# Rescheduling of the seven-product (Strassen–Winograd) feed-forward blocks and of the opening load order

A Trainium2 kernel in Tile, reviewed for correctness before it was run.

## The reference

~~~python
import math
import jax, jax.numpy as jnp
from jax import lax
import numpy as np
D_MODEL = 1024
BATCH = 1
SEQ = 256
DEPTH = 2
D_FF = 2816
EPS = 1e-6
Q_BLOCK = 128
NEG_INF = -1e30
MLA_HEADS = 8
MLA_NOPE_DIM = 64
MLA_ROPE_DIM = 32
MLA_V_DIM = 64
MLA_Q_RANK = 256
MLA_KV_RANK = 128
ROPE_BASE = 10000.0
DIFF_HEADS = 8
DIFF_HEAD_DIM = 32
POOL_WINDOWS = (2, 4, 8, 16)
POOL_GROUP = 128
POOL_WIDTH = POOL_GROUP * len(POOL_WINDOWS)
N_BRANCH = 3
BRANCH_WIDTH = 512
DIFF_QK = DIFF_HEADS * 2 * DIFF_HEAD_DIM
DIFF_V = DIFF_HEADS * 2 * DIFF_HEAD_DIM
GATE_WIDTH = N_BRANCH * D_MODEL
IN_SPLITS = (MLA_Q_RANK, MLA_KV_RANK, MLA_ROPE_DIM, DIFF_QK, DIFF_QK, DIFF_V, POOL_WIDTH, GATE_WIDTH)
IN_WIDTH = sum(IN_SPLITS)
kernel_name = "hybrid_mla_diffattn_pool_macaron"
def rmsnorm(x, g):
    xf = x.astype(jnp.float32)
    y = xf * lax.rsqrt(jnp.mean(xf * xf, axis=-1, keepdims=True) + EPS)
    return (y * g.astype(jnp.float32)).astype(x.dtype)
def swiglu(x, w_gate, w_up, w_down):
    return (jax.nn.silu(x @ w_gate) * (x @ w_up)) @ w_down
def rope(x, pos):
    half = x.shape[-1] // 2
    inv_freq = ROPE_BASE ** (-jnp.arange(half, dtype=jnp.float32) / half)
    ang = pos.astype(jnp.float32)[:, :, None, None] * inv_freq
    cos, sin = jnp.cos(ang), jnp.sin(ang)
    xf = x.astype(jnp.float32)
    x1, x2 = xf[..., :half], xf[..., half:]
    return jnp.concatenate([x1 * cos - x2 * sin, x2 * cos + x1 * sin], axis=-1).astype(x.dtype)
def sweep_query_blocks(fn, *qs):
    b, s = qs[0].shape[:2]
    nb = s // Q_BLOCK
    blocked = tuple(jnp.moveaxis(q.reshape((b, nb, Q_BLOCK) + q.shape[2:]), 1, 0) for q in qs)
    starts = jnp.arange(nb, dtype=jnp.int32) * Q_BLOCK
    out = lax.map(lambda a: fn(a[0], *a[1]), (starts, blocked))
    out = jnp.moveaxis(out, 0, 1)
    return out.reshape((b, s) + out.shape[3:])
def causal_mask(start, s):
    q_idx = start + jnp.arange(Q_BLOCK, dtype=jnp.int32)
    k_idx = jnp.arange(s, dtype=jnp.int32)
    return k_idx[None, :] <= q_idx[:, None]
def mla_mixer(c_q, c_kv, k_rope_raw, pos, q_norm, w_uq, kv_norm, w_ukv):
    b, s, _ = c_q.shape
    q = (rmsnorm(c_q, q_norm) @ w_uq).reshape(b, s, MLA_HEADS, MLA_NOPE_DIM + MLA_ROPE_DIM)
    q_nope, q_rope = q[..., :MLA_NOPE_DIM], rope(q[..., MLA_NOPE_DIM:], pos)
    kv = (rmsnorm(c_kv, kv_norm) @ w_ukv).reshape(b, s, MLA_HEADS, MLA_NOPE_DIM + MLA_V_DIM)
    k_nope, v = kv[..., :MLA_NOPE_DIM], kv[..., MLA_NOPE_DIM:]
    k_rope = rope(k_rope_raw[:, :, None, :], pos)[:, :, 0]
    scale = (MLA_NOPE_DIM + MLA_ROPE_DIM) ** -0.5
    def block(start, qn, qr):
        sc = jnp.einsum('bqhd,bkhd->bhqk', qn, k_nope) + jnp.einsum('bqhd,bkd->bhqk', qr, k_rope)
        sc = jnp.where(causal_mask(start, s), sc.astype(jnp.float32) * scale, NEG_INF)
        p = jax.nn.softmax(sc, axis=-1).astype(v.dtype)
        return jnp.einsum('bhqk,bkhd->bqhd', p, v)
    o = sweep_query_blocks(block, q_nope, q_rope)
    return o.reshape(b, s, MLA_HEADS * MLA_V_DIM)
def diff_mixer(q, k, v, pos, lq1, lk1, lq2, lk2, subln, lambda_init):
    b, s, _ = q.shape
    q = q.reshape(b, s, DIFF_HEADS, 2, DIFF_HEAD_DIM)
    k = k.reshape(b, s, DIFF_HEADS, 2, DIFF_HEAD_DIM)
    v = v.reshape(b, s, DIFF_HEADS, 2 * DIFF_HEAD_DIM)
    f32 = jnp.float32
    lam = (jnp.exp(jnp.sum(lq1.astype(f32) * lk1.astype(f32)))
           - jnp.exp(jnp.sum(lq2.astype(f32) * lk2.astype(f32))) + lambda_init)
    slopes = jnp.exp2(-8.0 * jnp.arange(1, DIFF_HEADS + 1, dtype=f32) / DIFF_HEADS)
    scale = DIFF_HEAD_DIM ** -0.5
    def block(start, qb, pb):
        sc = jnp.einsum('bqhmd,bkhmd->bmhqk', qb, k).astype(f32) * scale
        dist = jnp.abs(pb[:, :, None] - pos[:, None, :]).astype(f32)
        sc = sc - slopes[None, None, :, None, None] * dist[:, None, None]
        sc = jnp.where(causal_mask(start, s), sc, NEG_INF)
        p = jax.nn.softmax(sc, axis=-1)
        a = (p[:, 0] - lam * p[:, 1]).astype(v.dtype)
        return jnp.einsum('bhqk,bkhd->bqhd', a, v)
    o = sweep_query_blocks(block, q, pos)
    o = rmsnorm(o, subln) * (1.0 - lambda_init)
    return o.reshape(b, s, DIFF_HEADS * 2 * DIFF_HEAD_DIM)
def pool_mixer(p, pool_w, pool_b, pool_scale):
    b, s, _ = p.shape
    pf = p.astype(jnp.float32)
    cs = jnp.cumsum(pf, axis=1)
    t = jnp.arange(s, dtype=jnp.int32)
    outs = []
    for g, w in enumerate(POOL_WINDOWS):
        sl = slice(g * POOL_GROUP, (g + 1) * POOL_GROUP)
        c = cs[..., sl]
        prev = jnp.pad(c, ((0, 0), (w, 0), (0, 0)))[:, :s]
        cnt = jnp.minimum(t + 1, w).astype(jnp.float32)[None, :, None]
        outs.append((c - prev) / cnt - pf[..., sl])
    pooled = jnp.stack(outs, axis=2).astype(p.dtype)
    y = jnp.einsum('bsgc,gcd->bsgd', pooled, pool_w) + pool_b
    return y.reshape(b, s, POOL_WIDTH) * pool_scale
def setup_inputs(seed: int = 0) -> dict:
    key = jax.random.key(seed)
    ks = iter(jax.random.split(key, 40))
    f32 = jnp.float32
    def dense(shape, fan_in):
        return jax.random.normal(next(ks), shape, f32) * fan_in ** -0.5
    def gain(shape):
        return 1.0 + 0.02 * jax.random.normal(next(ks), shape, f32)
    x = jax.random.normal(next(ks), (BATCH, SEQ, D_MODEL), f32)
    offset = jax.random.randint(next(ks), (BATCH, 1), 0, 1024, dtype=jnp.int32)
    positions = (jnp.arange(SEQ, dtype=jnp.int32)[None, :] + offset).astype(jnp.int32)
    return {
        "x": x,
        "positions": positions,
        "ffn1_norm": gain((DEPTH, D_MODEL)),
        "ffn1_w_gate": dense((DEPTH, D_MODEL, D_FF), D_MODEL),
        "ffn1_w_up": dense((DEPTH, D_MODEL, D_FF), D_MODEL),
        "ffn1_w_down": dense((DEPTH, D_FF, D_MODEL), D_FF),
        "mix_norm": gain((DEPTH, D_MODEL)),
        "w_in": dense((DEPTH, D_MODEL, IN_WIDTH), D_MODEL),
        "mla_q_norm": gain((DEPTH, MLA_Q_RANK)),
        "mla_w_uq": dense((DEPTH, MLA_Q_RANK, MLA_HEADS * (MLA_NOPE_DIM + MLA_ROPE_DIM)), MLA_Q_RANK),
        "mla_kv_norm": gain((DEPTH, MLA_KV_RANK)),
        "mla_w_ukv": dense((DEPTH, MLA_KV_RANK, MLA_HEADS * (MLA_NOPE_DIM + MLA_V_DIM)), MLA_KV_RANK),
        "diff_lambda_q1": 0.1 * jax.random.normal(next(ks), (DEPTH, DIFF_HEAD_DIM), f32),
        "diff_lambda_k1": 0.1 * jax.random.normal(next(ks), (DEPTH, DIFF_HEAD_DIM), f32),
        "diff_lambda_q2": 0.1 * jax.random.normal(next(ks), (DEPTH, DIFF_HEAD_DIM), f32),
        "diff_lambda_k2": 0.1 * jax.random.normal(next(ks), (DEPTH, DIFF_HEAD_DIM), f32),
        "diff_subln": gain((DEPTH, 2 * DIFF_HEAD_DIM)),
        "pool_w": dense((DEPTH, len(POOL_WINDOWS), POOL_GROUP, POOL_GROUP), POOL_GROUP),
        "pool_b": 0.01 * jax.random.normal(next(ks), (DEPTH, len(POOL_WINDOWS), POOL_GROUP), f32),
        "pool_scale": 1.0 + 0.05 * jax.random.normal(next(ks), (DEPTH, POOL_WIDTH), f32),
        "w_branch": dense((DEPTH, N_BRANCH, BRANCH_WIDTH, D_MODEL), BRANCH_WIDTH),
        "w_out": dense((DEPTH, D_MODEL, D_MODEL), D_MODEL),
        "ffn2_norm": gain((DEPTH, D_MODEL)),
        "ffn2_w_gate": dense((DEPTH, D_MODEL, D_FF), D_MODEL),
        "ffn2_w_up": dense((DEPTH, D_MODEL, D_FF), D_MODEL),
        "ffn2_w_down": dense((DEPTH, D_FF, D_MODEL), D_FF),
        "final_norm": gain((D_MODEL,)),
    }
def reference(x, positions, ffn1_norm, ffn1_w_gate, ffn1_w_up, ffn1_w_down, mix_norm, w_in,
              mla_q_norm, mla_w_uq, mla_kv_norm, mla_w_ukv,
              diff_lambda_q1, diff_lambda_k1, diff_lambda_q2, diff_lambda_k2, diff_subln,
              pool_w, pool_b, pool_scale, w_branch, w_out,
              ffn2_norm, ffn2_w_gate, ffn2_w_up, ffn2_w_down, final_norm):
    b, s, d = x.shape
    split_idx = [int(v) for v in np.cumsum(IN_SPLITS)[:-1]]
    h = x
    for l in range(DEPTH):
        h = h + 0.5 * swiglu(rmsnorm(h, ffn1_norm[l]), ffn1_w_gate[l], ffn1_w_up[l], ffn1_w_down[l])
        u = rmsnorm(h, mix_norm[l])
        z = u @ w_in[l]
        c_q, c_kv, k_rope, dq, dk, dv, p_in, z_gate = jnp.split(z, split_idx, axis=-1)
        y_mla = mla_mixer(c_q, c_kv, k_rope, positions,
                          mla_q_norm[l], mla_w_uq[l], mla_kv_norm[l], mla_w_ukv[l])
        lambda_init = 0.8 - 0.6 * math.exp(-0.3 * l)
        y_diff = diff_mixer(dq, dk, dv, positions, diff_lambda_q1[l], diff_lambda_k1[l],
                            diff_lambda_q2[l], diff_lambda_k2[l], diff_subln[l], lambda_init)
        y_pool = pool_mixer(p_in, pool_w[l], pool_b[l], pool_scale[l])
        branches = jnp.stack([y_mla, y_diff, y_pool], axis=2)
        branches = jnp.einsum('bsnc,ncd->bsnd', branches, w_branch[l])
        gates = jax.nn.sigmoid(z_gate.reshape(b, s, N_BRANCH, d))
        merged = jnp.sum(gates * branches, axis=2)
        h = h + merged @ w_out[l]
        h = h + 0.5 * swiglu(rmsnorm(h, ffn2_norm[l]), ffn2_w_gate[l], ffn2_w_up[l], ffn2_w_down[l])
    return rmsnorm(h, final_norm)
_drawn_inputs = setup_inputs
def setup_inputs(seed=0):
    import zlib
    import numpy as np
    out = dict(_drawn_inputs(seed))
    spreads = {}
    factors = {'ffn1_norm': 4.339,
     'mix_norm': 2.69,
     'mla_q_norm': 8.0,
     'mla_kv_norm': 8.0,
     'diff_lambda_q2': 2.763,
     'diff_subln': 5.545,
     'pool_b': 8.0,
     'ffn2_norm': 5.885,
     'final_norm': 2.796}
    for name, (base, spread) in spreads.items():
        noise = np.random.default_rng([zlib.crc32(name.encode()), seed]).standard_normal(out[name].shape)
        drawn = base * np.exp(spread * noise) if base else spread * noise
        out[name] = __import__('jax').numpy.asarray(drawn.astype(out[name].dtype))
    for name, factor in factors.items():
        out[name] = (out[name] * factor).astype(out[name].dtype)
    return out
~~~

## The kernel before

This version passed the check below.

Parts that the change does not touch are left out, as marked.

~~~python
import math
from contextlib import ExitStack
import numpy as np
import concourse.bass as bass
import concourse.tile as tile
from concourse import mybir
from concourse.masks import make_identity
from concourse._compat import with_exitstack
F32 = mybir.dt.float32
F32R = mybir.dt.float32r
I32 = mybir.dt.int32
BF16 = mybir.dt.bfloat16
AF = mybir.ActivationFunctionType
ALU = mybir.AluOpType
AX = mybir.AxisListType
P = 128
D = 1024
S = 256
DEPTH = 2
DFF = 2816
EPS = 1e-6
KD = D // P
KF = DFF // P
NH = 8
ROPE_HALF = 16
MLA_SCALE = 96.0 ** -0.5
DIFF_SCALE = 32.0 ** -0.5
NEG = -1e30
def sevens(layer, pre):
    return (2048,) if (layer, pre) == (0, "ffn1") else (1024, 2048)
C_CQ, C_DQ, C_DK, C_DV, C_P, C_G = 0, 416, 928, 1440, 1952, 2464
SM_F1, SM_MX, SM_F2, SM_QN, SM_KVN, SM_SUB, SM_PB, SM_PS, SM_N = 0, 8, 16, 24, 26, 27, 28, 32, 36
SM_INV = SM_N * DEPTH
SM_RC = SM_INV + ROPE_HALF
SM_DS = SM_RC + 64
SM_SL = SM_DS + 4
SM_W = SM_SL + NH
def plan():
    tiles = []
    def add(name, layer, k, nk, c, nc_):
        tiles.append((name, layer, k, nk, c, nc_))
    def ffn(layer, pre):
        for c in range(0, 2 * DFF, 1024):
            blocks = range(c, min(c + 1024, 2 * DFF), 512)
            order = [(b, k) for k in (0, 4) for b in blocks] if c == 0 else [(b, k) for b in blocks for k in (0, 4)]
            if c // 2 in sevens(layer, pre):
                order = [(c, 0), (c + 512, 0), (c + 512, 4), (c, 4)]
            for b, k in order:
                add(f"{pre}_gu", layer, k, 4, b, 512)
        for half in range(2):
            for k in range(0, KF, 4):
                add(f"{pre}_w_down", layer, k, min(4, KF - k), half * 512, 512)
    for l in range(DEPTH):
        ffn(l, "ffn1")
# ... lines 55 to 73 left out
        ffn(l, "ffn2")
    return tiles
@with_exitstack
def trunk(ctx, tc, x, xt, positions, wall, small, lamrow, fnorm, out):
# ... lines 78 to 82 left out
    const = ctx.enter_context(tc.tile_pool(name="const", bufs=1))
    wp = ctx.enter_context(tc.tile_pool(name="wp", bufs=3))
    s8 = ctx.enter_context(tc.tile_pool(name="s8", bufs=1))
    tp = ctx.enter_context(tc.tile_pool(name="tp", bufs=2))
    sp = ctx.enter_context(tc.tile_pool(name="sp", bufs=4))
    pa = ctx.enter_context(tc.tile_pool(name="pa", bufs=4, space=bass.MemoryType.PSUM))
    pt = ctx.enter_context(tc.tile_pool(name="pt", bufs=3, space=bass.MemoryType.PSUM))
    po = ctx.enter_context(tc.tile_pool(name="po", bufs=1, space=bass.MemoryType.PSUM))
    def acc():
        return pa.tile([P, 512], F32, tag="acc", name="acc")
    def trp():
        return pt.tile([P, 512], F32, tag="tr", name="tr")
    def big(shape, dt, name):
        return s8.tile(shape, dt, tag="s8", name=name, bufs=7)
    def big2(shape, dt, name):
        return s8.tile(shape, dt, tag="y", name=name, bufs=3)
    h = const.tile([P, 2, D], F32, name="h")
    ident = const.tile([P, P], F32, name="ident")
    sm = const.tile([P, SM_W], F32, name="sm")
    mhalf = const.tile([P, 16], F32, name="mhalf")
    nc.scalar.dma_start(out=sm, in_=small)
    xT = s8.tile([P, KD, S], F32, tag="s8", name="xT", bufs=7)
    idle = const.tile([P, 256], BF16, name="idle")
    nc.vector.memset(idle, 0.0)
    ps_idle = trp()
    def idling(n):
        for i in range(n):
            nc.tensor.matmul(ps_idle[:, :256], lhsT=idle[:, :P], rhs=idle, start=True, stop=True)
    idling(24)
    make_identity(nc, ident)
    nc.vector.memset(mhalf, -0.5)
    def col(l, at, n=1):
        return sm[:, l * SM_N + at:l * SM_N + at + n]
    def wsrc(spec):
        _, _, _, nk, _, n = spec
        return wall[offs[spec]:offs[spec] + P * nk * n].rearrange("(p k n) -> p k n", p=P, k=nk)
    RAWS = 5
    latest = [None]
    def wraw(spec):
        latest[0] = spec
        raw = wp.tile([P, spec[3], spec[5]], F32, tag="raw", name="raw", bufs=RAWS)
        nc.sync.dma_start(out=raw, in_=wsrc(spec))
        return raw
    opening = []
    order_of = {t: i for i, t in enumerate(plan())}
    pending_splits = {}
    def wsplit(spec):
        if spec not in pending_splits:
            pending_splits[spec] = wsplit_now(spec)
        return pending_splits.pop(spec)
    def ahead():
        i = order_of[latest[0]] + 1
        if i < len(order_of):
            spec = plan()[i]
            pending_splits[spec] = wsplit_now(spec)
    def wsplit_now(spec):
        latest[0] = spec
        _, _, _, nk, _, n = spec
        raw = wp.tile([P, nk, n], F32, tag="raw", name="raw", bufs=RAWS)
        hi = wp.tile([P, nk, n], F32R, tag="hi", name="hi")
        lo = wp.tile([P, nk, n], F32R, tag="lo", name="lo")
        first = offs[spec] < 6 * P * 2048
        fl = lambda a: a.rearrange("p k n -> p (k n)")
        rawf, hif, lof = fl(raw), fl(hi), fl(lo)
        def split(ks):
            nc.scalar.copy(out=hif[:, ks], in_=rawf[:, ks])
            nc.vector.tensor_tensor(out=lof[:, ks], in0=rawf[:, ks], in1=hif[:, ks].bitcast(F32), op=ALU.subtract)
        if first:
            for k in range(nk):
                nc.sync.dma_start(out=raw[:, k], in_=wsrc(spec)[:, k])
                split(slice(k * n, (k + 1) * n))
                if opening:
                    opening.pop(0)()
            return hi, lo
        nc.sync.dma_start(out=raw, in_=wsrc(spec))
        step = nk * n // (1 if spec[0].startswith("ffn") else 2)
        for k in range(0, nk * n, step):
            split(slice(k, k + step))
        return hi, lo
    def mm3(ps, lh, ll, rh, rl, start, stop):
        nc.tensor.matmul(ps, lhsT=lh, rhs=rh, start=start, stop=False)
        nc.tensor.matmul(ps, lhsT=lh, rhs=rl, start=False, stop=False)
        nc.tensor.matmul(ps, lhsT=ll, rhs=rh, start=False, stop=stop)
    flat = lambda a: a.rearrange("p k n -> p (k n)")
    def parts(x):
        hi = wp.tile([P, 4, 512], F32R, tag="hi", name="hi")
        lo = wp.tile([P, 4, 512], F32R, tag="lo", name="lo")
        nc.scalar.copy(out=flat(hi), in_=flat(x))
        nc.vector.tensor_tensor(out=flat(lo), in0=flat(x), in1=flat(hi).bitcast(F32), op=ALU.subtract)
        return hi, lo
    class Seven:
        def __init__(self, xh, xl):
            self.xh, self.xl = xh, xl
            self.sh = None
        def stream(self, uh, ul):
            uf = big2([P, KD, S], F32, "uf")
            f = lambda a: a.rearrange("p k s -> p (k s)")
            nc.vector.tensor_tensor(out=f(uf), in0=f(uh).bitcast(F32), in1=f(ul).bitcast(F32), op=ALU.add)
            sf = big2([P, 4, 4, P], F32, "sf")
            a = lambda i, j: uf[:, 4 * j:4 * j + 4, i * P:(i + 1) * P]
            for dst, x, y, op in ((0, a(1, 0), a(1, 1), ALU.add), (1, sf[:, 0], a(0, 0), ALU.subtract),
                                  (2, a(0, 0), a(1, 0), ALU.subtract), (3, a(0, 1), sf[:, 1], ALU.subtract)):
                nc.vector.tensor_tensor(out=sf[:, dst], in0=x, in1=y, op=op)
            self.sh = big([P, 4, 4, P], F32R, "sh")
            self.sl = big([P, 4, 4, P], F32R, "sl")
            g = lambda x: x.rearrange("p s k q -> p (s k q)")
            nc.scalar.copy(out=g(self.sh), in_=g(sf))
            nc.vector.tensor_tensor(out=g(self.sl), in0=g(sf), in1=g(self.sh).bitcast(F32), op=ALU.subtract)
        def sums(self, specs):
            s11, s12, s22, self.s21 = specs
            self.b12, self.b11, self.b22 = wraw(s12), wraw(s11), wraw(s22)
            self.t1 = big2([P, 4, 512], F32, "t1")
            self.t2 = big([P, 4, 512], F32, "t2")
            sub = lambda o, x, y: nc.vector.tensor_tensor(out=flat(o), in0=flat(x), in1=flat(y), op=ALU.subtract)
            sub(self.t1, self.b12, self.b11)
            sub(self.t2, self.b22, self.t1)
            sub(self.b12, self.b22, self.b12)
            self.p1 = parts(self.b11)
        def more(self):
            self.b21 = wraw(self.s21)
            self.p5 = parts(self.t1)
        def product(self, ps, s, w, onto=False):
            for k in range(4):
                if isinstance(s, tuple):
                    tk = slice(s[0] * P, (s[0] + 1) * P)
                    xh, xl = self.xh(4 * s[1] + k)[:, tk], self.xl(4 * s[1] + k)[:, tk]
                else:
                    xh, xl = self.sh[:, s, k], self.sl[:, s, k]
                wh, wl = w[0][:, k, :], w[1][:, k, :]
                for n, (x, y) in enumerate(((xh, wh), (xh, wl), (xl, wh))):
                    nc.tensor.matmul(ps, lhsT=x, rhs=y, start=not onto and k == 0 and n == 0, stop=k == 3 and n == 2,
                                     skip_group_check=onto)
        def run(self, between):
            add = lambda o, x, y: nc.vector.tensor_tensor(out=o, in0=x, in1=y, op=ALU.add)
            tile_ = lambda name: tp.tile([P, 512], F32, tag="U", name=name, bufs=4)
            a = acc()
            self.product(a, (0, 0), self.p1)
            m1 = tile_("m1")
            nc.scalar.copy(out=m1, in_=a)
            p6 = parts(self.t2)
            d = acc()
            self.product(d, 0, self.p5)
            m5 = tile_("m5")
            nc.scalar.copy(out=m5, in_=d)
            nc.vector.tensor_tensor(out=flat(self.t1), in0=flat(self.b21), in1=flat(self.t2), op=ALU.subtract)
            between()
            p7 = parts(self.b12)
            b = acc()
            self.product(b, 1, p6)
            p2 = parts(self.b21)
            add(m1, b, m1)
            c = acc()
            self.product(c, 2, p7)
            p3 = parts(self.b22)
            u3 = tile_("u3")
            add(u3, c, m1)
            self.product(a, (0, 1), p2, True)
            p4 = parts(self.t1)
            add(m5, u3, m5)
            self.product(d, 3, p3, True)
            self.product(c, (1, 1), p4, True)
            ahead()
            c12 = tile_("c12")
            add(c12, d, m1)
            add(m1, c, m1)
            return (a, c12), (m1, m5)
    def gemm_tokens(specs, xh, xl, n, before=None, tail=1, early=None):
        ps = [acc(), acc()]
        last = specs[-1][2] + specs[-1][3] - 1
        parts = [[s] for s in specs[:-tail]] + [specs[-tail:]]
        for part in parts:
            w = [(s[2] + j, hi[:, j, :], lo[:, j, :]) for s in part for hi, lo in (wsplit(s),) for j in range(s[3])]
            if before and part is parts[-1]:
                before()
            if early and part is parts[0]:
                early()
            order = [(k, wh, wl, t) for k, wh, wl in w for t in range(2)]
            if part is parts[-1]:
                order.sort(key=lambda o: o[3])
            for k, wh, wl, t in order:
                tk = slice(t * P, (t + 1) * P)
                mm3(ps[t][:, :n], xh(k)[:, tk], xl(k)[:, tk], wh, wl, k == 0, k == last)
        return ps
    def rsqrt_mean(dst, src, n):
        nc.vector.tensor_scalar(out=dst, in0=src, scalar1=1.0 / n, scalar2=EPS, op0=ALU.mult, op1=ALU.add)
        nc.gpsimd.tensor_tensor(out=dst, in0=dst, in1=mhalf[:, :dst.shape[1]], op=ALU.pow)
    class Norm:
        def __init__(self, l, at):
            self.l, self.at = l, at
            self.hi = big([P, KD, S], F32R, "uhi")
            self.lo = big([P, KD, S], F32R, "ulo")
            self.ss = sp.tile([P, 2, 2], F32, tag="ss", name="ss", bufs=2)
        def half(self, n):
            for j in range(2):
                ps = trp()
                for i in range(2):
                    k = n * 4 + j * 2 + i
                    for t in range(2):
                        nc.tensor.transpose(
                            out=ps[:, (i * 2 + t) * P:(i * 2 + t + 1) * P],
                            in_=h[:, t, k * P:(k + 1) * P], identity=ident)
                for i in range(2):
                    k = n * 4 + j * 2 + i
                    g = col(self.l, self.at + k)
                    src = ps[:, i * S:(i + 1) * S]
                    nc.scalar.activation(out=self.hi[:, k, :], in_=src, func=AF.Identity, scale=g)
# ... lines 289 to 291 left out
            self.squares(n)
        def first(self, k):
            g = col(self.l, self.at + k)
            nc.sync.dma_start(out=xT[:, k, :], in_=xt[k * P:(k + 1) * P])
            nc.vector.tensor_scalar(out=self.hi[:, k, :], in0=xT[:, k, :], scalar1=g, scalar2=None, op0=ALU.mult)
            nc.vector.scalar_tensor_tensor(out=self.lo[:, k, :], in0=xT[:, k, :], scalar=g,
                                           in1=self.hi[:, k, :].bitcast(F32), op0=ALU.mult, op1=ALU.subtract)
        def squares(self, n):
            for t in range(2):
                sq = tp.tile([P, 512], F32, tag="C", name="sq")
                nc.scalar.activation(out=sq, in_=h[:, t, n * 512:(n + 1) * 512], func=AF.Square,
                                     accum_out=self.ss[:, n, t:t + 1])
        def factor(self):
            self.r = sp.tile([P, 2], F32, tag="r", name="r", bufs=2)
            nc.vector.tensor_tensor(out=self.r, in0=self.ss[:, 0, :], in1=self.ss[:, 1, :], op=ALU.add)
            rsqrt_mean(self.r, self.r, D)
        def row(self):
            dg = tp.tile([P, 2, P], F32, tag="C", name="dg")
            for t in range(2):
                nc.vector.tensor_scalar(out=dg[:, t, :], in0=ident, scalar1=self.r[:, t:t + 1], scalar2=None, op0=ALU.mult)
            prb = trp()
            nc.tensor.matmul(prb[:, :S], lhsT=ones, rhs=dg.rearrange("p t q -> p (t q)"), start=True, stop=True)
            rb = tp.tile([P, S], F32, tag="rb", name="rb", bufs=1)
            nc.vector.tensor_copy(out=rb, in_=prb[:, :S])
            return rb
        def xh(self, k):
            return self.hi[:, k, :]
        def xl(self, k):
            return self.lo[:, k, :]
    def split_evac(hi, lo, src, scale=None):
        if scale is None:
# ... lines 323 to 328 left out
    def ffn(l, pre, u, following, midway=None):
        ghi, glo = [], []
        opened = bool(opening)
        def turned(c, g):
            for j in range(0, g[0].shape[1] // P, 2):
# ... lines 334 to 339 left out
                if k % 8 == 0:
                    ghi.append(big([P, 8, S], F32R, "ghi"))
                    glo.append(big2([P, 8, S], F32R, "glo"))
                split_evac(ghi[k // 8][:, k % 8:k % 8 + 2, :].rearrange("p k s -> p (k s)"),
                           glo[k // 8][:, k % 8:k % 8 + 2, :].rearrange("p k s -> p (k s)"), ptr)
        pending = None
        for c in range(0, DFF, 512):
            n = min(512, DFF - c)
            if c == 1024 and midway:
                midway(g[0][:, :2])
            spec = lambda b, k: (f"{pre}_gu", l, k, 4, b, 512)
            if c == 0:
                ps = [[b() for _ in range(2)] for b in (acc, trp)]
                for k0 in (0, 4):
                    for m in range(2):
                        wh, wl = wsplit(spec(m * 512, k0))
                        for k in range(4):
                            for t in range(2):
                                tk = slice(t * P, (t + 1) * P)
                                mm3(ps[m][t], u.xh(k0 + k)[:, tk], u.xl(k0 + k)[:, tk], wh[:, k, :], wl[:, k, :],
                                    k0 + k == 0, k0 + k == KD - 1)
                if opened:
                    u.squares(0)
                    u.squares(1)
                u.factor()
                seven = Seven(u.xh, u.xl)
                if sevens(l, pre)[0] == 1024:
                    seven.stream(u.hi, u.lo)
            elif c in sevens(l, pre):
                rows = seven.run(lambda: turned(*pending))
                ps = [[rows[t][m] for t in range(2)] for m in range(2)]
            elif n == 512:
                ps = []
                for m in range(2):
                    ps.append(gemm_tokens([spec(2 * c + m * 512, k) for k in (0, 4)], u.xh, u.xl, 512))
                    if m == 0:
                        turned(*pending)
                        if c == 512 and not seven.sh:
                            seven.stream(u.hi, u.lo)
                    elif c + 512 in sevens(l, pre):
                        at = 2 * c + 1024
                        seven.sums([spec(at, 0), spec(at + 512, 0), spec(at + 512, 4), spec(at, 4)])
            else:
                both = gemm_tokens([spec(2 * c, k) for k in (0, 4)], u.xh, u.xl, 512, lambda: turned(*pending))
                ps = [[b[:, m * n:(m + 1) * n] for b in both] for m in range(2)]
            if c + 512 in sevens(l, pre):
                seven.more()
            elif c not in sevens(l, pre):
                ahead()
            g = []
            for t in range(2):
                r = u.r[:, t:t + 1]
                sg = tp.tile([P, n], F32, tag="B", name="sg")
                nc.scalar.activation(out=sg, in_=ps[0][t], func=AF.Silu, scale=r)
                gt = tp.tile([P, n], F32, tag="A", name="g", bufs=4)
                nc.vector.scalar_tensor_tensor(out=gt, in0=ps[1][t], scalar=r, in1=sg, op0=ALU.mult, op1=ALU.mult)
                g.append(gt)
            pending = c, g
        nxt = following() if following else None
        for half in range(2):
            pd = gemm_tokens([(f"{pre}_w_down", l, k, min(4, KF - k), half * 512, 512) for k in range(0, KF, 4)],
                             lambda k: ghi[k // 8][:, k % 8, :], lambda k: glo[k // 8][:, k % 8, :], 512,
                             tail=1 if nxt else 2, early=(lambda: turned(*pending)) if half == 0 else None)
            for t in range(2):
                hs = h[:, t, half * 512:(half + 1) * 512]
                nc.vector.scalar_tensor_tensor(out=hs, in0=pd[t], scalar=0.5, in1=hs, op0=ALU.mult, op1=ALU.add)
            if nxt:
                nxt.half(half)
            elif l == DEPTH - 1 and pre == "ffn2":
                last_half(half)
        return nxt
    cosk = const.tile([P, 2, ROPE_HALF], F32, name="cosk")
    sink = const.tile([P, 2, ROPE_HALF], F32, name="sink")
    cosq = const.tile([P, 2, ROPE_HALF], F32, name="cosq")
    sinq = const.tile([P, 2, ROPE_HALF], F32, name="sinq")
    mask = const.tile([P, S], F32, name="mask")
    ndist = const.tile([P, 2, S], F32, name="ndist")
    neglam = const.tile([P, DEPTH], F32, name="neglam")
    subc = const.tile([P, DEPTH], F32, name="subc")
    groups = [(0, range(p, NH, 2), P) for p in range(2)]
    groups += [(1, range(p + 4 * j, p + 4 * j + 4, 2), S) for j in range(2) for p in range(2)]
    def tables(after):
        pi = sp.tile([P, 2], I32, tag="pi", name="pi", bufs=1)
        pr = tp.tile([P, S], I32, tag="C", name="pr")
# ... lines 424 to 428 left out
        ci = sp.tile([P, 2, 2], I32, tag="ci", name="ci", bufs=1)
        cf = sp.tile([P, 2, 2], F32, tag="cf", name="cf", bufs=1)
        ri = tp.tile([P, 2, S], I32, tag="C", name="ri")
        rf = tp.tile([P, 2, S], F32, tag="B", name="rf")
# ... lines 433 to 449 left out
        pf = sp.tile([P, 2], F32, tag="pf", name="pf", bufs=1)
        nc.vector.tensor_copy(out=pf, in_=pi)
        ang = sp.tile([P, 2, ROPE_HALF], F32, tag="ang", name="ang", bufs=1)
        kk = sp.tile([P, 2, ROPE_HALF], F32, tag="kk", name="kk", bufs=1)
# ... lines 454 to 472 left out
        lr = tp.tile([P, DEPTH, 4, 32], F32, tag="C", name="lr")
        nc.scalar.dma_start(out=lr.rearrange("p l f d -> p (l f d)"), in_=lamrow.broadcast_to([P, DEPTH * P]))
        lpr = tp.tile([P, DEPTH, 2, 32], F32, tag="C", name="lpr")
        nc.vector.tensor_tensor(out=lpr, in0=lr[:, :, 0::2, :], in1=lr[:, :, 1::2, :], op=ALU.mult)
        le = sp.tile([P, DEPTH, 2], F32, tag="le", name="le", bufs=1)
# ... lines 478 to 484 left out
    def rope(eng, dst1, dst2, x1, x2, cos, sin, shape, out_shape=None):
        tmp = [sp.tile(shape, F32, tag="rt", name="rt", bufs=4) for _ in range(4)]
# ... lines 487 to 493 left out
    def mixing(l, u, following):
        wi = lambda c, n: [("w_in", l, k, 4, c, n) for k in (0, 4)]
        ps = gemm_tokens(wi(C_CQ, 416), u.xh, u.xl, 416)
        u.factor()
        rb = u.row()
        sq2 = sp.tile([P, 2, 2], F32, tag="sq2", name="sq2", bufs=2)
        r2 = sp.tile([P, 2], F32, tag="r2", name="r2", bufs=2)
        nc.vector.tensor_tensor(out=r2, in0=u.r, in1=u.r, op=ALU.mult)
        for t in range(2):
            for i, (a, b) in enumerate(((0, 256), (256, 384))):
                sq = tp.tile([P, 512], F32, tag="C", name="sq")
# ... lines 505 to 512 left out
        for t in range(2):
            nc.vector.tensor_scalar(out=sq2[:, t, :], in0=sq2[:, t, :], scalar1=u.r[:, t:t + 1], scalar2=None, op0=ALU.mult)
            c = tp.tile([P, 512], F32, tag="B", name="c")
            nc.vector.tensor_scalar(out=c[:, :256], in0=ps[t][:, :256], scalar1=sq2[:, t, 0:1], scalar2=None, op0=ALU.mult)
            nc.vector.tensor_scalar(out=c[:, 256:384], in0=ps[t][:, 256:384], scalar1=sq2[:, t, 1:2], scalar2=None, op0=ALU.mult)
            kr = sp.tile([P, 32], F32, tag="kr", name="kr", bufs=2)
# ... lines 519 to 522 left out
        cTh = tp.tile([P, 3, S], F32R, tag="cTh", name="cTh", bufs=1)
        cTl = tp.tile([P, 3, S], F32R, tag="cTl", name="cTl", bufs=1)
# ... lines 525 to 532 left out
        def gemm_dims(c, evac):
            w = [wsplit(spec) for spec in wi(c, 512)]
            for j in range(2):
                ps = acc()
                for i in range(2):
                    m = j * 2 + i
                    for k in range(KD):
                        wh, wl = w[k // 4]
                        mm3(ps[:, i * S:(i + 1) * S], wh[:, k % 4, m * P:(m + 1) * P], wl[:, k % 4, m * P:(m + 1) * P],
                            u.xh(k), u.xl(k), k == 0, k == KD - 1)
                evac(j, ps.rearrange("p (i s) -> p i s", i=2))
        def scaled(dst, const_):
            def evac(j, ps):
                for i in range(2):
                    nc.vector.scalar_tensor_tensor(out=dst[:, j * 2 + i, :], in0=ps[:, i, :], scalar=const_(j * 2 + i), in1=rb,
                                                   op0=ALU.mult, op1=ALU.mult)
            return evac
        yT = {}
        gemm_dims(C_P, scaled(pT, lambda j: 1.0))
        for j in range(2):
            ptr = trp()
# ... lines 554 to 557 left out
            for i in range(2):
# ... lines 559 to 561 left out
                else:
                    for e, copy in enumerate((nc.scalar.copy, nc.vector.tensor_copy)):
                        copy(out=k8[64:96, 4 * e:4 * e + 4, :],
                             in_=src[64:96].rearrange("p (o s) -> p o s", o=1).broadcast_to([32, 4, S]))
        gemm_dims(C_DQ, scaled(dqT, lambda j: sm[:, SM_DS + j:SM_DS + j + 1]))
        qns = []
        uqh, uql = wsplit(("mla_w_uq", l, 0, 2, 0, 768))
        for t in range(2):
            cb = cosq[:, t:t + 1, :].broadcast_to([P, 4, 16])
            sb = sinq[:, t:t + 1, :].broadcast_to([P, 4, 16])
            for j in range(2):
                ps = acc()
                for k in range(2):
                    tk, cs_ = slice(t * P, (t + 1) * P), slice(j * 384, (j + 1) * 384)
                    mm3(ps[:, :384], cTh[:, k, tk], cTl[:, k, tk], uqh[:, k, cs_], uql[:, k, cs_], k == 0, k == 1)
                psv = ps[:, :384].rearrange("p (h d) -> p h d", d=96)
                qn = tp.tile([P, 4, 96], F32, tag="qn", name="qn", bufs=4)
                qns.append((t, j, qn))
                qr = sp.tile([P, 4, 32], F32, tag="qr", name="qr", bufs=2)
# ... lines 581 to 584 left out
        for j in range(4):
            ps = acc()
            for i in range(2):
                m = j * 2 + i
                cs_ = slice(m * 64, (m + 1) * 64)
                mm3(ps[:64, i * S:(i + 1) * S], kvh[:, 0, cs_], kvl[:, 0, cs_], cTh[:, 2, :], cTl[:, 2, :], True, True)
            nc.vector.tensor_copy(out=kT[:64, 2 * j:2 * j + 2, :].rearrange("p i s -> p (i s)"), in_=ps[:64])
        for t in range(2):
            ps = acc()
            tk = slice(t * P, (t + 1) * P)
            mm3(ps, cTh[:, 2, tk], cTl[:, 2, tk], kvh[:, 0, 512:], kvl[:, 0, 512:], True, True)
            nc.scalar.copy(out=v8[:, 0, t, :], in_=ps)
        for t, j, qn in qns:
# ... lines 598 to 602 left out
        def scores_mla(g):
            qt, hds, nk = groups[g]
            ps = trp()
            for i, hd in enumerate(hds):
                nc.tensor.matmul(ps[:, i * nk:(i + 1) * nk], lhsT=qT[:, hd, qt * P:(qt + 1) * P], rhs=kT[:, hd, :nk],
                                 start=True, stop=True)
            return ps
        def scores_diff(g):
            qt, hds, nk = groups[g]
            ps = [trp(), trp()]
            for i, hd in enumerate(hds):
                for m in range(2):
                    a = ((hd % 2) * 2 + m) * 32
                    nc.tensor.matmul(ps[m][:, i * nk:(i + 1) * nk], lhsT=dqT[a:a + 32, hd // 2, qt * P:(qt + 1) * P],
                                     rhs=dkT[a:a + 32, hd // 2, :nk], start=True, stop=True)
            return ps
        def softmax(g, ps, bias, sums, slope):
            qt, hds, nk = groups[g]
            nh = len(hds)
            e = tp.tile([P, 512], F32, tag="A", name="e", bufs=4)
            mx = sp.tile([P, 4], F32, tag="mx", name="mx")
# ... lines 624 to 630 left out
            for i, hd in enumerate(hds):
                sl = slice(i * nk, (i + 1) * nk)
                nc.scalar.activation(out=e[:, sl], in_=e[:, sl], func=AF.Exp, bias=mx[:, i:i + 1],
                                     scale=-(2.0 ** -(hd + 1)) if slope else -1.0, accum_out=sums[:, i:i + 1])
            return e
        def attend(g, e, v, o):
            qt, hds, nk = groups[g]
# ... lines 638 to 640 left out
            eT = tp.tile([P, 512], F32, tag="C", name="eT")
# ... lines 642 to 648 left out
        def heads(ap):
            return ap.rearrange("p (h d) -> p h d", h=NH)
        def over64(ap):
            return ap.rearrange("p (h o) -> p h o", o=1).broadcast_to([P, NH, 64])
        def finish(branch, qt, o1, scale):
            y = yT[branch]
# ... lines 655 to 659 left out
        def normalised(o, sums):
            rs = sp.tile([P, NH], F32, tag="rs", name="rs")
            nc.vector.reciprocal(out=rs, in_=sums)
            o1 = tp.tile([P, 512], F32, tag="B", name="o1")
            nc.vector.tensor_tensor(out=heads(o1), in0=heads(o), in1=over64(rs), op=ALU.mult)
            return o1
        yT[0] = big2([P, 2, 4, S], F32R, "y0")
        late = []
        for qt in range(2):
            o = po.tile([P, 512], F32, tag="o", name="o")
            sums = sp.tile([P, NH], F32, tag="sum", name="sums")
            for g in range(6):
# ... lines 672 to 674 left out
                hs = slice(hds[0], hds[-1] + 1, 2)
                e = softmax(g, scores_mla(g), mask[:, S - nk:], sums[:, hs], False)
                attend(g, e, v8[:, 0], o)
            late.append((0, qt, normalised(o, sums), None))
            if qt == 1:
                finish(*late.pop(0))
        gemm_dims(C_DK, scaled(dkT, lambda j: 1.0))
        ps = gemm_tokens(wi(C_DV, 512), u.xh, u.xl, 512)
        for t in range(2):
# ... lines 684 to 702 left out
        for j in range(2):
            ps = acc()
            for i in range(2):
                g = 2 * j + i
                nc.tensor.matmul(ps[:, i * S:(i + 1) * S], lhsT=pw[:, g, :], rhs=pT[:, g, :], start=True, stop=True)
            y = tp.tile([P, 2, S], F32, tag="C", name="yp")
            for i in range(2):
# ... lines 710 to 714 left out
        for qt in range(2):
            o = po.tile([P, 512], F32, tag="o", name="o")
            s0 = sp.tile([P, NH], F32, tag="sum", name="s0")
            s1 = sp.tile([P, NH], F32, tag="sum1", name="s1", bufs=2)
            for g in range(6):
# ... lines 720 to 724 left out
                sc = scores_diff(g)
                e0 = softmax(g, sc[0], bs, s0[:, sl2], True)
                e1 = softmax(g, sc[1], bs, s1[:, sl2], True)
                cf = sp.tile([P, 4], F32, tag="cfd", name="cfd")
                nc.vector.reciprocal(out=cf[:, :nh], in_=s1[:, sl2])
# ... lines 730 to 737 left out
            sq = tp.tile([P, 512], F32, tag="C", name="sq")
            nc.vector.tensor_tensor(out=sq, in0=o1, in1=o1, op=ALU.mult)
            hs = sp.tile([P, NH], F32, tag="hs", name="hs")
# ... lines 741 to 746 left out
        rh = sp.tile([P, 2], F32, tag="rh", name="rh", bufs=2)
# ... lines 748 to 766 left out
        for half in range(2):
            for n, i in enumerate((2, 0, 1)):
                while n == 2 and late:
                    finish(*late.pop(0))
                ps = gemm_tokens([(f"w_branch{i}", l, 0, 4, half * 512, 512)],
                                 lambda k: yT[i][:, 0, k, :], lambda k: yT[i][:, 1, k, :], 512)
                if half and n == 0:
                    merged(0)
                for t in range(2):
# ... lines 776 to 779 left out
                    else:
                        tmp = tp.tile([P, 512], F32, tag="C", name="tmp")
# ... lines 782 to 784 left out
        for half in range(2):
            ps = gemm_tokens([("w_out", l, k, 4, half * 512, 512) for k in (0, 4)],
                             lambda k: mT[k // 4][:, 0, k % 4, :], lambda k: mT[k // 4][:, 1, k % 4, :], 512,
                             (lambda: merged(1)) if half == 0 else None)
            for t in range(2):
                hs = h[:, t, half * 512:(half + 1) * 512]
                nc.vector.tensor_tensor(out=hs, in0=ps[t], in1=hs, op=ALU.add)
            nxt.half(half)
        return nxt
    ones = const.tile([P, P], F32, name="ones")
    nc.vector.memset(ones, 1.0)
    hf = {}
    def last_half(n):
        if n == 0:
            hf["fn"] = big([P, D], F32, "fn")
            nc.scalar.dma_start(out=hf["fn"], in_=fnorm.broadcast_to([P, D]))
            hf["ss"] = sp.tile([P, 2, 2], F32, tag="ss", name="ss", bufs=2)
            hf["o"] = big([P, 2, D], F32, "of")
            hf["r"] = sp.tile([P, 2], F32, tag="r", name="r", bufs=2)
        ss, o, r = hf["ss"], hf["o"], hf["r"]
        ns = slice(n * 512, (n + 1) * 512)
        for t in range(2):
            sq = tp.tile([P, 512], F32, tag="C", name="sq")
            nc.scalar.activation(out=sq, in_=h[:, t, ns], func=AF.Square, accum_out=ss[:, n, t:t + 1])
            rt, s_ = r[:, t:t + 1], ss[:, n, t:t + 1]
            nc.vector.tensor_tensor(out=o[:, t, ns], in0=h[:, t, ns], in1=hf["fn"][:, ns], op=ALU.mult)
            if n == 0:
                nc.vector.tensor_scalar(out=rt, in0=s_, scalar1=1.0 / D, scalar2=EPS, op0=ALU.mult, op1=ALU.add)
                continue
            nc.vector.scalar_tensor_tensor(out=rt, in0=s_, scalar=1.0 / D, in1=rt, op0=ALU.mult, op1=ALU.add)
            nc.gpsimd.tensor_tensor(out=rt, in0=rt, in1=mhalf[:, :1], op=ALU.pow)
            nc.vector.tensor_scalar(out=o[:, t, :512], in0=o[:, t, :512], scalar1=rt, scalar2=None, op0=ALU.mult)
            nc.sync.dma_start(out=out[t * P:(t + 1) * P, :512], in_=o[:, t, :512])
            nc.scalar.activation(out=o[:, t, 512:], in_=o[:, t, 512:], func=AF.Identity, scale=rt)
            nc.scalar.dma_start(out=out[t * P:(t + 1) * P, 512:], in_=o[:, t, 512:])
    u = Norm(0, SM_F1)
    u.first(0)
    opening += [lambda k=k: u.first(k) for k in range(1, KD)] + [lambda: None] * 5
    opening += [lambda t=t, n=n: nc.sync.dma_start(out=h[:, t, n * 512:(n + 1) * 512],
                                                   in_=x[t * P:(t + 1) * P, n * 512:(n + 1) * 512])
                for n in range(2) for t in range(2)]
    for l in range(DEPTH):
        u = ffn(l, "ffn1", u, lambda: Norm(l, SM_MX), tables if l == 0 else None)
        u = mixing(l, u, lambda: Norm(l, SM_F2))
        u = ffn(l, "ffn2", u, (lambda: Norm(l + 1, SM_F1)) if l + 1 < DEPTH else None)
def packed_weights(inputs):
    arrays = {k: inputs[k] for k in ("ffn1_w_down", "w_in", "mla_w_uq", "w_out", "ffn2_w_down")}
    for pre in ("ffn1", "ffn2"):
        w = [inputs[f"{pre}_w_{n}"] for n in ("gate", "up")]
        arrays[f"{pre}_gu"] = np.concatenate([m[:, :, c:c + 512] for c in range(0, DFF, 512) for m in w], axis=2)
    ukv = inputs["mla_w_ukv"].reshape(DEPTH, P, NH, 2, 64)
    arrays["ukv"] = ukv.transpose(0, 1, 3, 2, 4).reshape(DEPTH, P, 1024)
    arrays["pool"] = inputs["pool_w"].reshape(DEPTH, 4 * P, P)
    for i in range(3):
        arrays[f"w_branch{i}"] = inputs["w_branch"][:, i]
    parts = []
    for name, l, k, nk, c, n in plan():
        block = arrays[name][l, k * P:(k + nk) * P, c:c + n]
        parts.append(block.reshape(nk, P, n).transpose(1, 0, 2).reshape(-1))
    return np.concatenate(parts)
def packed_small(inputs):
    small = np.zeros((P, SM_W), np.float32)
    for l in range(DEPTH):
        b = l * SM_N
        for at, name in ((SM_F1, "ffn1_norm"), (SM_MX, "mix_norm"), (SM_F2, "ffn2_norm"), (SM_QN, "mla_q_norm"),
                         (SM_KVN, "mla_kv_norm"), (SM_PB, "pool_b"), (SM_PS, "pool_scale")):
            v = inputs[name][l].reshape(-1, P)
            small[:, b + at:b + at + v.shape[0]] = v.T
        small[:64, b + SM_SUB] = inputs["diff_subln"][l]
        small[64:, b + SM_SUB] = inputs["diff_subln"][l]
    small[:, SM_INV:SM_INV + ROPE_HALF] = np.float32(10000.0) ** (-np.arange(ROPE_HALF, dtype=np.float32) / ROPE_HALF)
# ... lines 856 to 859 left out
    for g in range(4):
        small[:, SM_RC + g * 16:SM_RC + (g + 1) * 16] = np.float32(1) / np.minimum(np.arange(16) + 1, 2 << g).astype(np.float32)
    return small
def kernel(**inputs):
    import concourse.bacc as bacc
# ... lines 865 to 876 left out
    aps = [nc.dram_tensor(k, a.shape, mybir.dt.from_np(a.dtype), kind="ExternalInput").ap() for k, a in arrays.items()]
    out = nc.dram_tensor("out", (S, D), F32, kind="ExternalOutput").ap()
    with tile.TileContext(nc) as tc:
        trunk(tc, *aps, out)
    r = run_bass_kernel_spmd(nc, [arrays], core_ids=[0])
    return r.results[0]["out"].reshape(1, S, D)
~~~

## The change

The change starts the three weight loads and the weight differences of a seven-product block before the ordinary block in front of it, so that they hide behind its matmuls. Inside the block the seven products are reordered, so the second half of C11 starts early, and M6 and M7 now share one PSUM accumulator while M4 has its own. The final additions are rewritten to match. In the opening, the transposed-activation loads for k = 1..7 move one weight slice later, so that a second weight slice goes out ahead of them.

~~~diff
--- before.py
+++ after.py
@@ -196,10 +196,10 @@
             sub = lambda o, x, y: nc.vector.tensor_tensor(out=flat(o), in0=flat(x), in1=flat(y), op=ALU.subtract)
             sub(self.t1, self.b12, self.b11)
             sub(self.t2, self.b22, self.t1)
             sub(self.b12, self.b22, self.b12)
+        def more(self):
             self.p1 = parts(self.b11)
-        def more(self):
             self.b21 = wraw(self.s21)
             self.p5 = parts(self.t1)
         def product(self, ps, s, w, onto=False):
             for k in range(4):
@@ -218,35 +218,35 @@
             a = acc()
             self.product(a, (0, 0), self.p1)
             m1 = tile_("m1")
             nc.scalar.copy(out=m1, in_=a)
-            p6 = parts(self.t2)
+            p2 = parts(self.b21)
             d = acc()
             self.product(d, 0, self.p5)
             m5 = tile_("m5")
             nc.scalar.copy(out=m5, in_=d)
+            between()
+            p6 = parts(self.t2)
+            self.product(a, (0, 1), p2, True)
             nc.vector.tensor_tensor(out=flat(self.t1), in0=flat(self.b21), in1=flat(self.t2), op=ALU.subtract)
-            between()
-            p7 = parts(self.b12)
+            p3 = parts(self.b22)
             b = acc()
             self.product(b, 1, p6)
-            p2 = parts(self.b21)
+            u2 = tile_("u2")
+            add(u2, b, m1)
+            p4 = parts(self.t1)
+            self.product(d, 3, p3, True)
+            p7 = parts(self.b12)
+            c = acc()
+            self.product(c, (1, 1), p4)
+            add(u2, d, u2)
+            self.product(b, 2, p7, True)
+            ahead()
+            c21 = tile_("c21")
             add(m1, b, m1)
-            c = acc()
-            self.product(c, 2, p7)
-            p3 = parts(self.b22)
-            u3 = tile_("u3")
-            add(u3, c, m1)
-            self.product(a, (0, 1), p2, True)
-            p4 = parts(self.t1)
-            add(m5, u3, m5)
-            self.product(d, 3, p3, True)
-            self.product(c, (1, 1), p4, True)
-            ahead()
-            c12 = tile_("c12")
-            add(c12, d, m1)
-            add(m1, c, m1)
-            return (a, c12), (m1, m5)
+            add(m5, m1, m5)
+            add(c21, c, m1)
+            return (a, u2), (c21, m5)
     def gemm_tokens(specs, xh, xl, n, before=None, tail=1, early=None):
         ps = [acc(), acc()]
         last = specs[-1][2] + specs[-1][3] - 1
         parts = [[s] for s in specs[:-tail]] + [specs[-tail:]]
@@ -369,17 +369,19 @@
                 rows = seven.run(lambda: turned(*pending))
                 ps = [[rows[t][m] for t in range(2)] for m in range(2)]
             elif n == 512:
                 ps = []
+                if c + 512 in sevens(l, pre):
+                    at = 2 * c + 1024
+                    last = latest[0]
+                    seven.sums([spec(at, 0), spec(at + 512, 0), spec(at + 512, 4), spec(at, 4)])
+                    latest[0] = last
                 for m in range(2):
                     ps.append(gemm_tokens([spec(2 * c + m * 512, k) for k in (0, 4)], u.xh, u.xl, 512))
                     if m == 0:
                         turned(*pending)
                         if c == 512 and not seven.sh:
                             seven.stream(u.hi, u.lo)
-                    elif c + 512 in sevens(l, pre):
-                        at = 2 * c + 1024
-                        seven.sums([spec(at, 0), spec(at + 512, 0), spec(at + 512, 4), spec(at, 4)])
             else:
                 both = gemm_tokens([spec(2 * c, k) for k in (0, 4)], u.xh, u.xl, 512, lambda: turned(*pending))
                 ps = [[b[:, m * n:(m + 1) * n] for b in both] for m in range(2)]
             if c + 512 in sevens(l, pre):
@@ -818,9 +820,9 @@
             nc.scalar.activation(out=o[:, t, 512:], in_=o[:, t, 512:], func=AF.Identity, scale=rt)
             nc.scalar.dma_start(out=out[t * P:(t + 1) * P, 512:], in_=o[:, t, 512:])
     u = Norm(0, SM_F1)
     u.first(0)
-    opening += [lambda k=k: u.first(k) for k in range(1, KD)] + [lambda: None] * 5
+    opening += [lambda: None] + [lambda k=k: u.first(k) for k in range(1, KD)] + [lambda: None] * 4
     opening += [lambda t=t, n=n: nc.sync.dma_start(out=h[:, t, n * 512:(n + 1) * 512],
                                                    in_=x[t * P:(t + 1) * P, n * 512:(n + 1) * 512])
                 for n in range(2) for t in range(2)]
     for l in range(DEPTH):
~~~

## The check

The check is the build for the chip, then a run in the instruction-level simulator with its race detector on. The run must end, and the outputs must be finite and agree with the reference within bounds. The ways it can end:

A. it passes
B. a data race: two accesses to the same memory (SBUF, PSUM or DRAM) that nothing orders, a PSUM bank conflict among them
C. a semaphore race: a wait that different increments can meet, or an increment or clear that is not ordered with a wait and can change what the wait sees
D. deadlock or hang: instructions wait on each other for ever, whether the build finds the cycle, the simulator stops, or the run times out
E. NaN or inf turns up in an output or on the way
F. wrong values: finite, but they differ from the reference by more than the check allows
G. a read of memory that was never written or still holds another tile's data, or an access out of bounds
H. the build refuses the kernel: no space, an operand or instruction that the hardware rules do not allow, or a check of the builder such as low-precision accumulation
I. the chip stops the program with an error

## The review, before the run

**Algebra of `run`.** This is the riskiest part, since every product but the first two changed place.
- From `stream`, sf0..3 are S1 = A21+A22, S2 = S1−A11, S3 = A11−A21 and S4 = A12−S2.
- From `sums`, t1 = B12−B11, t2 = B22−t1, and `b12` becomes B22−B12. Later t1 becomes B21−t2, which is −T4.
- `a` = A11·B11, is copied to `m1`, then gains A12·B21. That is C11.
- `d` = S1·T1 (M5), is copied to `m5`, then gains S4·B22.
- `b` = S2·T2. `add(u2, b, m1)` gives M1+M6, and `add(u2, d, u2)` adds M5+M3. That is C12.
- `self.product(b, 2, p7, True)` makes `b` = M6+M7, so `add(m1, b, m1)` is U3. `add(m5, m1, m5)` is C22.
- `c` = −A22·T4, so `add(c21, c, m1)` is C21.
- The return `(a, u2), (c21, m5)` matches `rows[t][m]`. Rounding differs only in the order of fp32 sums.

**Values overwritten in place.** `p5 = parts(self.t1)` is emitted in `more`, before t1 is rewritten in `run`. `p4` follows the rewrite. `p6` and the rewrite both only read t2. `p7` reads `b12` after its in-place update. Tile orders these by tile access.

**PSUM.** a, d, b, c are four `acc` banks of four, first written in that order, as before. `c` now starts fresh with `start=True`. `b` is continued with `start=False`, and no other matmul touches its bank in between, so its written bits stay set, as the Trainium skill's PSUM page requires. `u2` reads `b` before the second product is emitted. Each add has at most one PSUM input.

**`hi`/`lo`, 3 slots.** The order is X0..X3, p1, p5, p2, p6, p3, p4, p7, ahead.
- p6 needs p1 free: `a`'s first product is earlier.
- p3 needs p5 free: `d`'s first product is earlier.
- p4 needs p2 free: `self.product(a, (0, 1), p2, True)` is earlier.
- p7 needs p6 free and `ahead()` needs p3 free; both products are earlier.
- Moving `p1` into `more` keeps `sums` from holding a pair during the preceding gemms.

**`raw`, 5 slots.** `sums` holds b12, b11 and b22 through the preceding block, so the remaining weight tiles of that block rotate through 2 slots. Each is released by its own split. Then b21 makes four and the `ahead()` tile five.

**Tag `y`, 3 slots.** With sevens (1024, 2048) the order is uf, sf, t1, glo0, t1', glo1, glo2. uf and sf are finished before glo0 needs a slot. At c=1536 the live set is glo0, t1', glo1. glo2 comes after p4 of the second run. For layer 0 ffn1 the order is glo0, uf, sf, t1, glo1, glo2, which also fits.

**Tag `s8`, 7 slots.** The peak at c=1536 is uhi, ulo, sh, sl, ghi0, t2', ghi1: exactly seven. It is the same count as before, since the first t2 died in the run at 1024. This has no spare slot.

**Tag `U`, 4 slots.** m1, m5, u2, c21: four. The next run's tiles come after the gate reads.

**`latest`.** It is restored after `sums`, then advanced by the two gemms, and set to s21 in `more`. s21 is last in the plan's order for that block, so `ahead()` picks the right next tile.

**Opening.** Each of the first specs pops four entries.
- Spec 1 pops a no-op and first(1..3), so its matmuls on k 0..3 have their operands.
- Spec 2 pops first(4..7).
- Spec 3 pops four no-ops and uses k 4..7.
- Spec 4 pops the four `h` loads, ahead of `u.squares`. The total stays 16.

One more no-op in front would have left k=3 unwritten when it was read; with one it fits.

**Least trusted place:** `sums` moved in front of the gemms, where s8 and y are full at c=1536. In program order every allocation still finds a slot freed by code emitted earlier, and first writes follow code order within each tag, so no cycle forms.

Chances: A 93%, B 1%, C 0.5%, D 2.5%, E 0.5%, F 1%, G 0.5%, H 0.7%, I 0.3%.

Forecast: A.

## The result

The version passed the check.

## An earlier try

An earlier version of this change read memory that it had not written, or went out of bounds:

~~~text
RuntimeError: Attempt to read data for sbuf tensor h_79 (id: 6) accessed memory that's uninitialized
~~~

From that version to this one:

~~~diff
--- before.py
+++ after.py
@@ -815,19 +815,19 @@
                 continue
             nc.vector.scalar_tensor_tensor(out=rt, in0=s_, scalar=1.0 / D, in1=rt, op0=ALU.mult, op1=ALU.add)
             nc.gpsimd.tensor_tensor(out=rt, in0=rt, in1=mhalf[:, :1], op=ALU.pow)
             nc.vector.tensor_scalar(out=o[:, t, :512], in0=o[:, t, :512], scalar1=rt, scalar2=None, op0=ALU.mult)
             nc.sync.dma_start(out=out[t * P:(t + 1) * P, :512], in_=o[:, t, :512])
             nc.scalar.activation(out=o[:, t, 512:], in_=o[:, t, 512:], func=AF.Identity, scale=rt)
             nc.scalar.dma_start(out=out[t * P:(t + 1) * P, 512:], in_=o[:, t, 512:])
     u = Norm(0, SM_F1)
     u.first(0)
-    opening += [lambda: None] + [lambda k=k: u.first(k) for k in range(1, KD)] + [lambda: None] * 7
+    opening += [lambda: None] + [lambda k=k: u.first(k) for k in range(1, KD)] + [lambda: None] * 4
     opening += [lambda t=t, n=n: nc.sync.dma_start(out=h[:, t, n * 512:(n + 1) * 512],
                                                    in_=x[t * P:(t + 1) * P, n * 512:(n + 1) * 512])
                 for n in range(2) for t in range(2)]
     for l in range(DEPTH):
         u = ffn(l, "ffn1", u, lambda: Norm(l, SM_MX), tables if l == 0 else None)
         u = mixing(l, u, lambda: Norm(l, SM_F2))
         u = ffn(l, "ffn2", u, (lambda: Norm(l + 1, SM_F1)) if l + 1 < DEPTH else None)
 def packed_weights(inputs):
     arrays = {k: inputs[k] for k in ("ffn1_w_down", "w_in", "mla_w_uq", "w_out", "ffn2_w_down")}
~~~

## Which parts matter

Each of these was run through the same check:

- the change without its part at lines 200 to 201 (from `self.p1 = parts(self.b11)`) of the kernel before: passed the check

## Why

**The opening order.** This is where the evidence decides.

- `first = offs[spec] < 6 * P * 2048` covers six weight tiles. Each has four slices, and each slice pops one entry of `opening`.
- The `c == 0` block takes four of those tiles, so 16 entries are popped before `u.squares(0)` and `u.squares(1)` read `h`.
- In the version that passed, the list is 1 no-op, 7 calls of `u.first`, 4 no-ops and 4 loads of `h`: 16. The `h` loads are entries 13 to 16, and the last is popped on the fourth tile's last slice.
- The earlier try differed only in `[lambda: None] * 7`, which makes 19 entries with the `h` loads at 16 to 19.
- There, only the load for n = 0, t = 0 came before `u.squares`. The other three fell to the fifth tile, which `ahead()` fetches after the squares in code order. By the code, `squares(0)` at t = 1 therefore read unwritten bytes; the tool message names the tensor and not the instruction: "sbuf tensor h_79 (id: 6) accessed memory that's uninitialized".

The front end is equally tight. `u.first(3)` is entry 4, popped on the first tile's last slice, just before the matmuls that read k = 0..3. A second no-op in front would, by the count, push it past them (not run).

**PSUM groups in `run`.** The first product into each of `a`, `d`, `b` and `c` has `start=True`. Only `a`, `d` and `b` are continued, with `onto`.

- Each partial result needed alone is read out before its continuation: `nc.scalar.copy(out=m1, in_=a)`, `nc.scalar.copy(out=m5, in_=d)` and `add(u2, b, m1)` all come first in code. Tile orders the later matmul after these reads.
- Had `self.product(b, 2, p7, True)`, with its `p7`, been moved ahead of `add(u2, b, m1)`, C12 would have gained M7 and been wrong but finite (not run).
- The sums resolve to C12 = M1+M6+M5+M3, C22 = M1+M6+M7+M5 and C21 = M1+M6+M7+A22·(B21−T2). This matches `return (a, u2), (c21, m5)`.

**Operands rewritten in place.** `more` takes `p5` from `t1` before `run` overwrites `t1`, and `p4` is taken after. `u2` reads M1 from `m1` before `add(m1, b, m1)` replaces it.

**Slots.** Moving `sums` forward holds three of five `raw` slots through the preceding block. The fourth and fifth still rotate, each freed by its own split. At c = 1536, `s8` holds uhi, ulo, sh, sl, ghi0, t2 and ghi1, which is all seven. `y` holds glo0, t1 and glo1, which is all three. The holders that must leave are finished in code emitted earlier.

**The part left out.** With `self.p1 = parts(self.b11)` kept in `sums`, the check also passes. Holding one of three `hi`/`lo` pairs through the gemms is therefore not a fault, and the move to `more` is not needed to pass the check.

**Not settled.** The runs do not show how close the values are to the bounds. Nor do they show whether one more held tile in `s8` or `y` would deadlock. In the lines printed, `latest[0] = last` has no reader before later loads overwrite it, so its absence would probably pass (not run).

## On a chip

The Trainium skill's page "PSUM — Partial Sum Buffer" says the chip raises no error when written bits are mishandled, so the continued sums in `a`, `b` and `d` rest on comparing values, and the simulated comparison covers only its model of those bits. Nothing shown says how the float32r products round on silicon, or whether the new order is faster.

## The review in hindsight

The forecast was right. The deciding step was the count in the opening: "Spec 4 pops the four `h` loads, ahead of `u.squares`. The total stays 16." The earlier try is exactly a breach of that count.

One gap is real. The review named only the slip at the front ("One more no-op in front would have left k=3 unwritten") and did not say outright that the tail has no spare entry either, though its count of 16 implies it. Its least trusted place was `sums`, where slots are full but freed in order. The place that had in fact failed was the opening list.

The remark on `latest` is right: `more` sets the value that `ahead()` reads. It did not add that the restored value has no reader in the lines printed. The note on `p1` is correct as a matter of slot pressure, and the run without that move shows it is not a condition for passing.

## What to carry to other kernels

Where side work is attached to a loop by popping a list, count entries against pops up to the first reader of each entry's result, at both ends of the list. Padding that shifts a load by a few entries can move it behind its reader in code order, and then the read finds unwritten memory. When partial sums in PSUM are shared between products, check that each value needed alone is copied or added out before the continuing matmul is emitted.
